# A change to a kernel

A Trainium2 kernel in Tile. Each change is traced through the code before it is run; then its result is given, and at the end why.

## The inputs

From the reference program:

~~~python
D_MODEL = 1024
BATCH = 1
SEQ = 512
DEPTH = 2
DEC_BATCH = 1
DEC_SEQ = 64
PAST_LEN = 256
CHUNK = 64
N_META = 16
D_RNN = D_MODEL
N_RNN_BLOCKS = 8
RNN_BLOCK = D_RNN // N_RNN_BLOCKS
CONV_W = 4
LRU_C = 8.0
N_HEADS = 8
HEAD_DIM = D_MODEL // (2 * N_HEADS)
V_DIM = 2 * HEAD_DIM
QK_W = N_HEADS * 2 * HEAD_DIM
D_ATT = N_HEADS * V_DIM
IN_COLS = 2 * D_RNN + 2 * QK_W + 2 * D_ATT + 2 * D_MODEL
Q_BLOCK = 128
ROPE_THETA = 10000.0
EPS = 1e-6
kernel_name = "hawk_diffattn_gated_stream_step"
F32 = jnp.float32
_drawn_inputs = setup_inputs
def setup_inputs(seed: int = 0) -> dict:
    key = jax.random.key(seed)
    ks = jax.random.split(key, 32)
    def nrm(k, shape, scale):
        return jax.random.normal(k, shape, F32) * scale
    u = jax.random.uniform(ks[12], (DEPTH, D_RNN), F32, 0.9, 0.999)
    return {
        "x_prompt": nrm(ks[0], (BATCH, SEQ, D_MODEL), 1.0),
        "x_sample": nrm(ks[1], (DEC_BATCH, DEC_SEQ, D_MODEL), 1.0),
        "cache_k": nrm(ks[2], (DEPTH, DEC_BATCH, PAST_LEN, N_HEADS, 2, HEAD_DIM), 1.0),
        "cache_v": nrm(ks[3], (DEPTH, DEC_BATCH, PAST_LEN, N_HEADS, V_DIM), 1.0),
        "state_conv": nrm(ks[4], (DEPTH, DEC_BATCH, CONV_W - 1, D_RNN), 1.0),
        "state_rnn": nrm(ks[5], (DEPTH, DEC_BATCH, D_RNN), 0.5),
        "meta_tokens": nrm(ks[6], (N_META, D_MODEL), 1.0),
        "norm_w": 1.0 + nrm(ks[7], (DEPTH, D_MODEL), 0.01),
        "w_in": nrm(ks[8], (DEPTH, D_MODEL, IN_COLS), D_MODEL ** -0.5),
        "conv_w": nrm(ks[9], (DEPTH, CONV_W, D_RNN), CONV_W ** -0.5),
        "conv_b": nrm(ks[10], (DEPTH, D_RNN), 0.01),
        "w_rg": nrm(ks[11], (DEPTH, N_RNN_BLOCKS, RNN_BLOCK, RNN_BLOCK), RNN_BLOCK ** -0.5),
        "b_rg": nrm(ks[13], (DEPTH, D_RNN), 0.01),
        "w_ig": nrm(ks[14], (DEPTH, N_RNN_BLOCKS, RNN_BLOCK, RNN_BLOCK), RNN_BLOCK ** -0.5),
        "b_ig": nrm(ks[15], (DEPTH, D_RNN), 0.01),
        "lru_lambda": jnp.log(u) - jnp.log1p(-u),
        "lambda_q1": nrm(ks[16], (DEPTH, HEAD_DIM), 0.1),
        "lambda_k1": nrm(ks[17], (DEPTH, HEAD_DIM), 0.1),
        "lambda_q2": nrm(ks[18], (DEPTH, HEAD_DIM), 0.1),
        "lambda_k2": nrm(ks[19], (DEPTH, HEAD_DIM), 0.1),
        "subln_w": 1.0 + nrm(ks[20], (DEPTH, V_DIM), 0.01),
        "w_proj_rnn": nrm(ks[21], (DEPTH, D_RNN, D_MODEL), D_RNN ** -0.5),
        "w_proj_att": nrm(ks[22], (DEPTH, D_ATT, D_MODEL), D_ATT ** -0.5),
        "w_out": nrm(ks[23], (DEPTH, D_MODEL, D_MODEL), D_MODEL ** -0.5),
        "final_norm_w": 1.0 + nrm(ks[24], (D_MODEL,), 0.01),
    }
def setup_inputs(seed=0):
    import zlib
    import numpy as np
    out = dict(_drawn_inputs(seed))
    spreads = {}
    factors = {'norm_w': 4.846,
     'b_rg': 8.0,
     'b_ig': 8.0,
     'lambda_q2': 2.682,
     'lambda_k2': 8.0,
     'subln_w': 8.0,
     'final_norm_w': 32.409,
     'cache_k': 8.0,
     'cache_v': 8.0,
     'conv_b': 4.622}
    for name, (base, spread) in spreads.items():
        noise = np.random.default_rng([zlib.crc32(name.encode()), seed]).standard_normal(out[name].shape)
        drawn = base * np.exp(spread * noise) if base else spread * noise
        out[name] = __import__('jax').numpy.asarray(drawn.astype(out[name].dtype))
    for name, factor in factors.items():
        out[name] = (out[name] * factor).astype(out[name].dtype)
    return out
~~~

## The kernel

This version passes the check below.

~~~python
import math
from contextlib import ExitStack
import numpy as np
import concourse.bass as bass
import concourse.tile as tile
from concourse import mybir
from concourse._compat import with_exitstack
import concourse._compat as _compat
def _warn_once_fixed(msg, *args, **kwargs):
    kwargs.pop("level", None)
    pass
_compat.warn_once_per_call_stack = _warn_once_fixed
_compat.log.warn_once_per_call_stack = _warn_once_fixed
try:
    import concourse.bass as _b
    _b.log.warn_once_per_call_stack = _warn_once_fixed
except Exception:
    pass
FT = mybir.dt.float32
FR = mybir.dt.float32r
BF = mybir.dt.bfloat16
I32 = mybir.dt.int32
AF = mybir.ActivationFunctionType
OP = mybir.AluOpType
AX = mybir.AxisListType
D = 1024
DEPTH = 2
NS, NM, NF = 64, 16, 512
T = NS + NM + NF
PAST = 256
NH = 8
KT = 8
EPS = 1e-6
XR, ZR, QO, KO, VO, ZA, GR, GA = [i * 1024 for i in range(8)]
TW = 596
ARENA = 46
POOL_LO = {("Z", 0), ("Z", 1), ("A", 0)}
MASKED = -3.0e38
def f32(ap):
    return ap.bitcast(FT)
def type_segments(l, c0, n):
    bounds = ((0, 64, "S"), (64, 80, "M"), (80, T, "F")) if l == 0 else ((0, 16, "M"), (16, 80, "S"), (80, T, "F"))
    out = []
    for a, b, t in bounds:
        lo, hi = max(a, c0), min(b, c0 + n)
        if lo < hi:
            out.append((lo, hi - lo, t, lo - a))
    return out
CANON = {"S": 0, "M": 64, "F": 80}
def canon_segments(l, c0, n):
    if l == 0:
        return [(c0, n, c0)]
    return [(a, m, CANON[t] + i) for a, m, t, i in type_segments(l, c0, n)]
def order_rnn():
    return ("ga0 ga1 ga2 ga3 ga4 ga5 ga6 ga7 xr0 zr0 xr1 zr1 xr2 zr2 xr3 zr3 xr4 zr4 pa0 pa1 xr5 zr5 pa2 "
            "xr6 zr6 pa3 xr7 zr7 pa4 pa5 pa6 pa7").split()
def block_order(l):
    out = [f"{x}{h}" for h in range(NH) for x in "ABVZ"] + order_rnn()
    for nm in ("gr", "pr") + (("out",) if l < DEPTH - 1 else ("outa", "outb")):
        out += [f"{nm}{j}" for j in range(KT)]
    return out
BLOCKS = [(l, nm) for l in range(DEPTH) for nm in block_order(0)]
@with_exitstack
def tile_kernel(ctx, tc, I, O):
    nc = tc.nc
    V, S, P, PE, SY = nc.vector, nc.scalar, nc.gpsimd, nc.tensor, nc.sync
    ctx.enter_context(tc.manual_schedule())
    def pool(name, **kw):
        return tc.tile_pool(name=name, bufs=1, reuse_waits="tile", **kw)
    cn = ctx.enter_context(pool("cn"))
    wp = ctx.enter_context(pool("wp"))
    sm = ctx.enter_context(pool("sm"))
    ar = ctx.enter_context(pool("ar"))
    dr = ctx.enter_context(tc.tile_pool(name="dr", bufs=1, space=bass.MemoryType.DRAM))
    ps = ctx.enter_context(pool("ps", space=bass.MemoryType.PSUM))
    def blk(name, dt=FT, w=T):
        return ar.tile([128, w], dt, name=name, tag="blk", bufs=ARENA)
    def ps_d():
        return ps.tile([128, 512], FT, name="pd", bufs=2)
    def ps_t():
        return ps.tile([128, 512], FT, name="pt", bufs=3)
    def ps_s():
        return ps.tile([128, 2, 512], FT, name="pss")
    def ps_o():
        return ps.tile([128, 512], FT, name="po")
    def small(name, n, dt=FT, bufs=2):
        return sm.tile([128, n], dt, name=name, bufs=bufs)
    seq, index = [], {}
    def add(key, *loads):
        index[key] = len(seq)
        seq.append(loads)
    for l in range(DEPTH):
        for nm in block_order(l):
            add((l, nm), I["w"][BLOCKS.index((l, nm.replace("outa", "out").replace("outb", "out")))])
    names = {n: k for k, n in index.items()}
    stg, wt = {}, {}
    def wdma(n):
        if n < len(seq):
            stg[n] = []
            for src in seq[n]:
                t = wp.tile([128, KT, 128], FT, name="stg", bufs=4)
                SY.dma_start(t, src)
                stg[n].append(t)
    def wparts(piece):
        n, q = divmod(piece, 2)
        k = slice(4 * q, 4 * q + 4)
        yield stg[n][0][:, k], wt[n][0][:, k], wt[n][1][:, k]
    def whi(piece):
        n, q = divmod(piece, 2)
        if n < len(seq):
            if q == 0:
                wt[n] = [wp.tile([128, KT, 128], FR, name=x, bufs=3) for x in ("wh", "wl")]
            for src, hi, lo in wparts(piece):
                S.activation(hi, src, AF.Copy)
    def wlo(piece, E=V):
        if piece < 2 * len(seq):
            for src, hi, lo in wparts(piece):
                E.tensor_tensor(lo, src, f32(hi), op=OP.subtract)
    deferred = []
    def later(f):
        deferred.append(f)
    def flush():
        fs = deferred[:]
        deferred.clear()
        for f in fs:
            f()
    def after_units(n, f):
        later(f if n == 1 else lambda: after_units(n - 1, f))
    active = []
    def step():
        for g in list(active):
            try:
                next(g)
            except StopIteration:
                active.remove(g)
    upto = {}
    def ahead(f, last, *x):
        for i in range(upto[f], last + 1):
            f(i, *x)
        upto[f] = max(upto[f], last + 1)
    def dense(key, xs, evac, cols, hook=None, banks=(ps_d, ps_d)):
        n = index[key]
        single = len(cols) == 1
        ahead(wdma, n + 3 + single)
        wh, wl = wt[n]
        xh, xl = xs
        for hf, (c0, m) in enumerate(cols):
            p = banks[hf]()
            i = 0
            for k in range(KT):
                for a, b in ((wh, xh), (wh, xl), (wl, xh)):
                    PE.matmul(p[:, :m], a[:, k], b[k][:, c0:c0 + m], start=(i == 0), stop=(i == 23))
                    i += 1
            flush()
            if hook:
                hook(hf)
            evac(hf, c0, m, p)
            step()
            if single:
                ahead(whi, 2 * n + 5)
            ahead(wlo, 2 * n + (5 if single else hf + 3), P if (key[1][0], hf) in POOL_LO and key[1][1] != "0" else V)
            ahead(whi, 2 * n + (6 if single else hf + 4))
        del wt[n]
    ALL = [(0, 296), (296, 296)]
    def live(l):
        return ALL if l == 0 else [(16, 288), (304, 288)]
    prm = cn.tile([128, 218], FT, name="prm")
    S.dma_start(prm[:, :16], I["prm"][:, :16])
    ones = cn.tile([128, 128], FT, name="ones")
    V.memset(ones, 1.0)
    xk = [blk("xk") for _ in range(KT)]
    for n in range(2):
        stg[n] = [wp.tile([128, KT, 128], FT, name="stg", bufs=4)]
    for k in range(KT):
        if k % 2 == 0:
            SY.dma_start(stg[0][0][:, k:k + 2], seq[0][0][:, k:k + 2])
        SY.dma_start(xk[k], I["x"][k])
        if k % 2 == 0:
            SY.dma_start(stg[1][0][:, k:k + 2], seq[1][0][:, k:k + 2])
    wdma(2)
    ident = cn.tile([128, 128], FT, name="ident")
    SY.dma_start(ident, I["ident"])
    wdma(3)
    rcs = cn.tile([128, 2, T], FT, name="rcs")
    rc, rs = rcs[:, 0], rcs[:, 1]
    rb = cn.tile([128, T], FT, name="rb")
    def load_rope(l, q):
        q.dma_start(rcs, I["rope"][l])
    load_rope(0, SY)
    SY.dma_start(prm[:, 16:], I["prm"][:, 16:])
    lamin = blk("lamin", w=512).rearrange("p (a l d) -> p a l d", a=4, l=DEPTH)
    SY.dma_start(lamin, bass.AP(tensor=I["lam"].tensor, offset=I["lam"].offset, ap=[[0, 128], [1, 512]]))
    msk = cn.tile([128, 416], BF, name="msk")
    SY.dma_start(msk, I["msk"])
    MAGIC = 0x5F3759DF
    def rsqrt(x, n, E=V):
        y = small("ny", 8)[:, :n]
        a = small("na", 8)[:, :n]
        b = small("nb", 8)[:, :n]
        E.tensor_scalar(y.bitcast(I32), x.bitcast(I32), -0.5, float(MAGIC), op0=OP.mult, op1=OP.add)
        E.tensor_scalar(b, x, -0.5, None, op0=OP.mult)
        for _ in range(3):
            E.tensor_tensor(a, y, y, op=OP.mult)
            E.tensor_tensor(a, a, b, op=OP.mult)
            if E is V:
                E.scalar_tensor_tensor(y, a, 1.5, y, op0=OP.add, op1=OP.mult)
            else:
                E.tensor_scalar(a, a, 1.5, None, op0=OP.add)
                E.tensor_tensor(y, y, a, op=OP.mult)
        return y
    TILES = [(80 + 128 * i, 128) for i in range(4)] + [(0, 80)]
    def rstd(ss, n=5, E=V):
        v = small("v5", 5)[:, :n]
        E.tensor_scalar(v, ss, 1.0 / D, EPS, op0=OP.mult, op1=OP.add)
        return rsqrt(v, n, E)
    def sums(xs, tiles, p=None, between=None):
        p = p or ps_t()
        for t, (c, n) in enumerate(tiles):
            for i, x in enumerate(xs):
                PE.matmul(p[:n, t:t + 1], x[:, c:c + n], ones[:, 0:1], start=(i == 0), stop=(i == len(xs) - 1))
        full = [t for t, (c, n) in enumerate(tiles) if n == 128]
        assert full == list(range(len(full)))
        if len(full) == len(tiles):
            return rstd(p[:, :len(tiles)], len(tiles))
        ss = small("ssl", 5)[:, :len(tiles)]
        V.memset(ss, 1.0)
        V.tensor_copy(ss[:, :len(full)], p[:, :len(full)])
        for t in range(len(full), len(tiles)):
            n = tiles[t][1]
            V.tensor_copy(ss[:n, t:t + 1], p[:n, t:t + 1])
        if between:
            between()
        return rstd(ss, len(tiles))
    def set_rb(y, E=V, pm=None):
        pf = ps_t()
        pm = (pm or ps_t())[:, 128:208]
        for t, (c, n) in enumerate(TILES):
            dg = sm.tile([128, 128], FT, name="dg", bufs=3)
            E.tensor_scalar(dg[:n, :n], ident[:n, :n], y[:n, t:t + 1], None, op0=OP.mult)
            p = pf[:, 128 * t:128 * t + 128] if t < 4 else pm[:, :n]
            PE.matmul(p, ones[:n, :], dg[:n, :n], start=True, stop=True)
            if t == 1:
                S.activation(rb[:, 80:336], pf[:, :256], AF.Copy)
        S.activation(rb[:, 336:], pf[:, 256:], AF.Copy)
        S.activation(rb[:, :80], pm[:, :80], AF.Copy)
    def scale_rope():
        V.tensor_tensor(rc, rc, rb, op=OP.mult)
        V.tensor_tensor(rs, rs, rb, op=OP.mult)
    hsp = [[I["x"][k] for k in range(KT)], dr.tile([KT, 128, T], FT, name="hsp1")]
    hb = cn.tile([128, 32], FT, name="hb")
    spc = cn.tile([128, 2, 16], FT, name="spc")
    lm = cn.tile([128, 8], FT, name="lm")
    def norm_w(l, j): return prm[:, 8 * l + j:8 * l + j + 1]
    def conv_w(l, k, j): return prm[:, 16 + 32 * l + 8 * k + j:16 + 32 * l + 8 * k + j + 1]
    def conv_b(l, j): return prm[:, 80 + 8 * l + j:80 + 8 * l + j + 1]
    def state_rnn(l, j): return prm[:, 144 + 8 * l + j:144 + 8 * l + j + 1]
    def state_conv(l, k, j): return prm[:, 160 + 24 * l + 8 * k + j:160 + 24 * l + 8 * k + j + 1]
    def half_brg(l, j): return hb[:, 8 * l + j:8 * l + j + 1]
    def half_big(l, j): return hb[:, 16 + 8 * l + j:16 + 8 * l + j + 1]
    def sp_m4(l, j): return spc[:, 0, 8 * l + j:8 * l + j + 1]
    def sp_p2(l, j): return spc[:, 1, 8 * l + j:8 * l + j + 1]
    def neg_lam(l): return lm[:, 4 + l:5 + l]
    def sub_w(l): return lm[:, 6 + l:7 + l]
    lam_init = [0.8 - 0.6 * math.exp(-0.3 * l) for l in range(DEPTH)]
    def parameter_steps():
        yield
        lsc = blk("lsc", w=64)
        for l in range(DEPTH):
            for c in range(2):
                V.scalar_tensor_tensor(lsc, lamin[:, 2 * c, l], 1.0, lamin[:, 2 * c + 1, l], op0=OP.mult, op1=OP.mult,
                                       accum_out=lm[:, 2 * c + l:2 * c + l + 1])
        sp = blk("sp", w=64).rearrange("p (a b) -> p a b", a=4)
        lamb = prm[:, 128:144]
        S.activation(lm[:, 0:4], lm[:, 0:4], AF.Exp)
        S.activation(sp[:, 0], lamb, AF.Abs)
        S.activation(sp[:, 0], sp[:, 0], AF.Exp, scale=-1.0)
        P.tensor_tensor(lm[:, 4:6], lm[:, 2:4], lm[:, 0:2], op=OP.subtract)
        for l in range(DEPTH):
            P.tensor_scalar(lm[:, 4 + l:5 + l], lm[:, 4 + l:5 + l], -lam_init[l], None, op0=OP.add)
            P.tensor_scalar(lm[:, 6 + l:7 + l], prm[:, 208 + l:209 + l], 0.5 * (1.0 - lam_init[l]), None, op0=OP.mult)
        for _ in range(8):
            yield
        V.tensor_scalar(sp[:, 1], sp[:, 0], 2.0, None, op0=OP.add)
        V.reciprocal(sp[:, 1], sp[:, 1])
        V.tensor_tensor(sp[:, 0], sp[:, 0], sp[:, 1], op=OP.mult)
        yield
        V.tensor_tensor(sp[:, 1], sp[:, 0], sp[:, 0], op=OP.mult)
        V.tensor_scalar(sp[:, 2], sp[:, 1], 2.0 / 17, 2.0 / 15, op0=OP.mult, op1=OP.add)
        for c in (13, 11, 9, 7, 5, 3, 1):
            yield
            V.tensor_tensor(sp[:, 2], sp[:, 2], sp[:, 1], op=OP.mult)
            V.tensor_scalar(sp[:, 2], sp[:, 2], 2.0 / c, None, op0=OP.add)
        yield
        V.tensor_tensor(sp[:, 2], sp[:, 2], sp[:, 0], op=OP.mult)
        V.tensor_scalar(sp[:, 3], lamb, -1.0, 0.0, op0=OP.mult, op1=OP.max)
        V.tensor_tensor(sp[:, 2], sp[:, 2], sp[:, 3], op=OP.add)
        yield
        V.tensor_scalar(spc[:, 0], sp[:, 2], -4.0, None, op0=OP.mult)
        V.tensor_scalar(spc[:, 1], sp[:, 2], 2.0, None, op0=OP.mult)
        V.tensor_scalar(hb, prm[:, 96:128], 0.5, None, op0=OP.mult)
    def split(x, c0=0, name="s", hi_in=None, lo_in=None):
        hi, lo = (hi_in or blk)(name + "h", FR), (lo_in or blk)(name + "l", FR)
        S.activation(hi[:, c0:], x[:, c0:], AF.Copy)
        later(lambda: V.tensor_tensor(lo[:, c0:], x[:, c0:], f32(hi[:, c0:]), op=OP.subtract))
        return hi, lo
    hwh, hwl = [blk("hwh", FR) for _ in range(KT)], [blk("hwl", FR) for _ in range(KT)]
    first, second = [ps_d(), ps_d()], ps_s()
    banks = [first, [second[:, 0], second[:, 1]]]
    idle = sm.tile([128, 1], FT, name="idle")
    S.activation(idle, ones[:, :1], AF.Copy)
    po = ps_o()
    for _ in range(10):
        PE.matmul(po[:, :128], ones, ones, start=True, stop=True)
    acc0 = blk("acc")
    for n in range(2):
        wt[n] = [wp.tile([128, KT, 128], FR, name=x, bufs=3) for x in ("wh", "wl")]
    def first_parts(n, k):
        kk = slice(k, k + 2)
        S.activation(wt[n][0][:, kk], stg[n][0][:, kk], AF.Copy)
        V.tensor_tensor(wt[n][1][:, kk], stg[n][0][:, kk], f32(wt[n][0][:, kk]), op=OP.subtract)
    def third_parts():
        wlo(4)
        wlo(5, P)
    for k in range(KT):
        if k % 2 == 0:
            first_parts(0, k)
        S.activation(hwh[k], xk[k], AF.Copy, scale=norm_w(0, k))
        V.scalar_tensor_tensor(hwl[k], xk[k], norm_w(0, k), f32(hwh[k]), op0=OP.mult, op1=OP.subtract)
        if k % 2 == 0:
            first_parts(1, k)
        sq = acc0 if k == 0 else blk("sq")
        S.activation(sq, xk[k], AF.Square)
        if 0 < k < KT - 1:
            P.tensor_tensor(acc0, acc0, sq, op=OP.add)
        if k == KT - 1:
            whi(4)
            whi(5)
            pm0 = ps_t()
            y0 = sums([acc0, sq], TILES, pm0, third_parts)
        for n in range(2):
            for i, (a, b) in enumerate(((0, hwh), (0, hwl), (1, hwh))):
                for hf, (c0, m) in enumerate(ALL):
                    PE.matmul(banks[n][hf][:, :m], wt[n][a][:, k], b[k][:, c0:c0 + m], start=(k == 0 and i == 0),
                              stop=(k == KT - 1 and i == 2))
    xk = None
    del wt[0], wt[1]
    wdma(4)
    upto.update({wdma: 5, wlo: 6, whi: 6})
    def head_steps(l, h, at, shared, QF, KF, kcv, vT, gate, oa):
        AM, qlz, vt, vm = shared
        n_keys = 336 if l == 0 else 320
        kc, cv = kcv[:, :PAST], kcv[:, PAST:].rearrange("p (t e) -> p t e", t=2)
        ks = [at.tile([128, PAST + T], FR, name=f"ks{c}") for c in range(2)]
        qs = [blk(f"qs{c}", FR) for c in range(2)]
        a, b = slice(0, 64), slice(64, 128)
        for c, own in enumerate((a, b)):
            S.activation(ks[c][own, :PAST], kc[own], AF.Copy)
        def cache_lows():
            V.tensor_tensor(ks[0][b, :PAST], kc[a], f32(ks[0][a, :PAST]), op=OP.subtract)
            V.tensor_tensor(ks[1][a, :PAST], kc[b], f32(ks[1][b, :PAST]), op=OP.subtract)
        later(cache_lows)
        yield
        def build(c):
            own, oth = (a, b) if c == 0 else (b, a)
            S.activation(ks[c][own, PAST:], KF[own, :T], AF.Copy)
            S.activation(qs[c][own], QF[own, :T], AF.Copy, scale=0.125)
            S.activation(qs[c][oth], QF[own, :T], AF.Copy, scale=0.125)
            def lows():
                V.tensor_tensor(ks[c][oth, PAST:], KF[own, :T], f32(ks[c][own, PAST:]), op=OP.subtract)
                V.scalar_tensor_tensor(qlz[c][own], QF[own, :T], 0.125, f32(qs[c][own]), op0=OP.mult, op1=OP.subtract)
            later(lows)
        Z = at.tile([128, 2, 5], FT, name="Z", bufs=2)
        ss = at.tile([128, 5], FT, name="ss", bufs=2)
        P.memset(Z, 1.0)
        P.memset(ss, 1.0)
        AT, PT, pcs = {}, {}, {}
        def scores(p, slot, c, q0, nq, k0, n, mask):
            nn = max(n, 256)
            PE.matmul(p[:nq, slot, :nn], qs[c][:, q0:q0 + nq], ks[c][:, k0:k0 + nn], start=True, stop=False)
            if mask == "S":
                PE.matmul(p[:nq, slot, :n], msk[:, :80], msk[:, 80:80 + n], start=False, stop=False)
            PE.matmul(p[:nq, slot, :nn], qlz[c][:, q0:q0 + nq], ks[c][:, k0:k0 + nn], start=False, stop=True)
        def combine(i, nq, n):
            rz = at.tile([128, 1], FT, name="rz", bufs=2)
            V.reciprocal(rz[:nq], Z[:nq, 1, i:i + 1])
            V.scalar_tensor_tensor(rz[:nq], rz[:nq], neg_lam(l)[:nq], Z[:nq, 0, i:i + 1], op0=OP.mult, op1=OP.mult)
            AT[i] = blk("AT")
            if i == 4:
                P.memset(AT[i][:, n:384], 0.0)
            p0, p1 = pcs[i, 0], pcs[i, 1]
            V.scalar_tensor_tensor(AT[i][:nq, :n], p1[:nq, :n], rz[:nq], p0[:nq, :n], op0=OP.mult, op1=OP.add)
            if i < 4:
                later(lambda: S.activation(AM[:, i, :NM], AT[i][:, :NM], AF.Copy))
        def S_step(i, c=None):
            if i < 4:
                q0, nq, k0, n, mask = 80 + 128 * i, 128, PAST + 64, 16 + 128 * (i + 1), "F"
            else:
                q0, nq, k0, n, mask = 0, 80, 0, n_keys, "S" if l == 0 else None
            p = ps_s()
            nm = at.tile([128, 2], FT, name="nm", bufs=2)
            if c is None:
                for cc in range(2):
                    scores(p, cc, cc, q0, nq, k0, n, mask)
                if mask == "F":
                    V.memset(p[:64, :, n - 64:n], MASKED)
                V.tensor_reduce(nm[:nq], p[:nq, :, :n], axis=AX.X, op=OP.max, negate=True)
                for cc in range(2):
                    pcs[i, cc] = blk("P")
                    S.activation(pcs[i, cc][:nq, :n], p[:nq, cc, :n], AF.Exp, bias=nm[:nq, cc:cc + 1],
                                 accum_out=Z[:nq, cc, i:i + 1])
                later(lambda: combine(i, nq, n))
            else:
                scores(p, 0, c, q0, nq, k0, 264, None)
                scores(p, 1, c, q0, nq, k0 + 264, 264, None)
                V.memset(p[:64, 1, 200:264], MASKED)
                V.tensor_reduce(nm[:, :1], p[:, :, :264], axis=AX.XY, op=OP.max, negate=True)
                pcs[i, c] = blk("P")
                S.activation(pcs[i, c][:, :528].rearrange("p (a b) -> p a b", a=2), p[:, :, :264], AF.Exp,
                             bias=nm[:, :1], accum_out=Z[:, c, i:i + 1])
                if c == 1:
                    later(lambda: combine(i, 128, 528))
        def T_step(i):
            n = 128 * (i + 1)
            V.transpose(AB[:, 2 * i * (i + 1):2 * (i + 1) * (i + 2)].rearrange("p a b -> p (a b)"), AT[i][:, 16:16 + n])
        def T_sample():
            A = AT[4]
            pa = ps_t()
            for j in range(3):
                PE.transpose(pa[:, 80 * j:80 * j + 80], A[:80, 128 * j:128 * (j + 1)], ident[:80, :80])
            PT[4] = at.tile([128, 3, 80], FT, name="PT4")
            S.activation(PT[4].rearrange("p a b -> p (a b)"), pa[:, :240], AF.Copy)
        def PV_step(i, p):
            nq = 128 if i < 4 else 80
            if i < 4:
                j0 = i * (i + 1) // 2
                o = p[:, :128]
                PE.matmul(o, PM, vm[:, i], start=True, stop=False)
                for j in range(i + 1):
                    PE.matmul(o, PT[0][:, j0 + j], vt[:, j], start=False, stop=(j == i))
            else:
                t = PT[4]
                for j in range(2):
                    PE.matmul(p[:nq, :128], t[:, j], cv[:, j], start=(j == 0), stop=False)
                PE.matmul(p[:nq, :128], t[:, 2], vt[:, 4], start=False, stop=True)
            S.activation(oraw[:nq, i], p[:nq, :128], AF.Copy)
            sq = at.tile([128, 128], FT, name="sq")
            S.activation(sq[:nq], oraw[:nq, i], AF.Square, accum_out=ss[:nq, i:i + 1])
        build(0)
        yield
        build(1)
        yield
        S_step(3, 0)
        yield
        S_step(3, 1)
        kv = at.tile([128, 19, 32], FT, name="kv")
        kvd = dr.tile([608, 128], FT, name=f"kv{l}{h}")
        V.transpose(kv.rearrange("p a b -> p (a b)"), vT)
        SY.dma_start(O["new_k"][l, h], KF[:, :T])
        SY.dma_start(O["new_v"][l, h], vT[:, :T])
        yield
        S_step(2)
        yield
        for g in range(4):
            r = slice(32 * g, 32 * g + 32)
            SY.dma_start(kvd.rearrange("(b i) c -> i b c", i=32)[:, :, r], kv[r])
        S_step(1)
        AB = at.tile([128, 40, 32], FT, name="AB")
        T_step(3)
        yield
        S_step(0)
        T_step(2)
        yield
        SY.dma_start(vt[:, 0:4], kvd[80:T].rearrange("(j p) e -> p j e", p=128))
        SY.dma_start(vt[:80, 4], kvd[:80])
        for i in range(4):
            SY.dma_start(vm[32 * i:32 * i + NM, i], kvd[64:80])
        S_step(4)
        T_step(1)
        yield
        T_step(0)
        yield
        PM = at.tile([128, 128], FT, name="PM")
        pm = ps_t()
        PE.transpose(pm[:, :128], AM.rearrange("p a b -> p (a b)"), ident)
        S.activation(PM, pm[:, :128], AF.Copy)
        pd = dr.tile([32, 40, 4, 32], FT, name=f"pd{l}{h}")
        for g in range(4):
            SY.dma_start(pd[:, :, g], AB[32 * g:32 * g + 32])
        T_sample()
        yield
        PT[0] = at.tile([128, 10, 128], FT, name="PT")
        for g in range(4):
            SY.dma_start(PT[0][32 * g:32 * g + 32], pd.rearrange("r (j m) q t -> r j m (q t)", m=4)[:, :, g])
        yield
        yield
        yield
        oraw = at.tile([128, 5, 128], FT, name="oraw")
        P.memset(oraw[64:, 4], 0.0)
        PV_step(3, ps_o())
        PV_step(2, ps_t())
        yield
        PV_step(1, ps_o())
        PV_step(0, ps_t())
        yield
        PV_step(4, ps_t())
        rz0 = at.tile([128, 5], FT, name="rz0", bufs=2)
        V.reciprocal(rz0, Z[:, 0])
        yield
        v = at.tile([128, 5], FT, name="vv", bufs=2)
        P.tensor_tensor(v, ss, rz0, op=OP.mult)
        P.tensor_tensor(v, v, rz0, op=OP.mult)
        P.tensor_scalar(v, v, 1.0 / 128, EPS, op0=OP.mult, op1=OP.add)
        y = rsqrt(v, 5, P)
        P.tensor_tensor(y, y, rz0, op=OP.mult)
        yield
        on = oraw
        P.tensor_tensor(on[:, 0:4], oraw[:, 0:4], y[:, 0:4].unsqueeze(2).to_broadcast([128, 4, 128]), op=OP.mult)
        P.tensor_scalar(on[:80, 4], oraw[:80, 4], y[:80, 4:5], None, op0=OP.mult)
        yield
        yield
        yield
        ob = at.tile([128, 20, 32], FT, name="ob")
        V.transpose(ob.rearrange("p a b -> p (a b)"), on.rearrange("p a b -> p (a b)"))
        yield
        od = dr.tile([32, 20, 4, 32], FT, name=f"od{l}{h}")
        for g in range(4):
            SY.dma_start(od[:, :, g], ob[32 * g:32 * g + 32])
        yield
        zg = gate()
        o = oa[h] = blk("oa")
        c0 = 0 if l == 0 else 16
        ov = od.rearrange("r (i a) q t -> r i a (q t)", a=4)
        for g in range(4):
            SY.dma_start(o[32 * g:32 * g + 32, 80:].rearrange("r (i t) -> r i t", t=128), ov[:, :4, g])
        SY.dma_start(o[:, c0:80], ov[:, 4, :, :80 - c0].rearrange("r a t -> a r t"))
        yield
        yield
        V.scalar_tensor_tensor(o[:, c0:], o[:, c0:], sub_w(l), zg[:, c0:], op0=OP.mult, op1=OP.mult)
    def head(l, h, at, shared, hw, oa, hook, after):
        kcv = at.tile([128, 512], FT, name="kcv", bufs=3)
        SY.dma_start(kcv, I["cache"][l, h])
        vT, zt, zg = [None] * 3
        xc, xs, QK = {}, {}, {}
        def evac_qk(x):
            def evac(hf, c0, m, p):
                if hf == 0:
                    xc[x], xs[x] = blk("xc", w=608), blk("xs")
                for a, n, cc in canon_segments(l, c0, m):
                    V.tensor_tensor(xc[x][:, cc:cc + n], p[:, a - c0:a - c0 + n], rc[:, a:a + n], op=OP.mult)
                    V.tensor_tensor(xs[x][:, cc:cc + n], p[:, a - c0:a - c0 + n], rs[:, a:a + n], op=OP.mult)
                if hf == 1:
                    after_units(1, swap)
            def swap():
                r = blk("xr")
                for g in range(4):
                    SY.dma_start(r[32 * (g ^ 1):32 * (g ^ 1) + 32, :T], xs[x][32 * g:32 * g + 32, :T])
                P.memset(xc[x][:, T:], 0.0)
                def rotated():
                    QK[x] = xc[x]
                    P.tensor_tensor(xc[x][:, :T], xc[x][:, :T], r[:, :T], op=OP.add)
                after_units(1, rotated)
            return evac
        evac_a, evac_b = evac_qk(0), evac_qk(1)
        def evac_v(hf, c0, m, p):
            nonlocal vT
            if hf == 0:
                vT = blk("vT", w=608)
                P.memset(vT[:, T:], 0.0)
            for a, n, cc in canon_segments(l, c0, m):
                V.tensor_tensor(vT[:, cc:cc + n], p[:, a - c0:a - c0 + n], rb[:, a:a + n], op=OP.mult)
        def evac_z(hf, c0, m, p):
            nonlocal zt, zg
            if hf == 0:
                zt, zg = blk("zt"), blk("zg")
            silu(zt, zg, c0, m, p)
        if l == 0 and h == 0:
            def rb_now(hf):
                if hf == 0:
                    set_rb(y0, V, pm0)
                    ahead(whi, 7)
                    ahead(wlo, 6)
                    active.append(parameter_steps())
                else:
                    scale_rope()
            dense((l, f"V{h}"), hw, evac_v, ALL, rb_now, (ps_o, ps_t))
            for i, (c0, m) in enumerate(ALL):
                evac_a(i, c0, m, banks[0][i])
            for i, (c0, m) in enumerate(ALL):
                evac_b(i, c0, m, banks[1][i])
        elif hook:
            held = []
            def hold(hf, c0, m, p):
                held.append((hf, c0, m, p))
            def evac_ab(hf, c0, m, p):
                hold(hf, c0, m, p)
                if hf == 0:
                    after()
                    for x in held[:2]:
                        evac_a(*x)
                else:
                    for x in held[2:]:
                        evac_b(*x)
            dense((l, f"A{h}"), hw, hold, ALL, hook)
            two = ps_s()
            dense((l, f"B{h}"), hw, evac_ab, ALL, None, (lambda: two[:, 0], lambda: two[:, 1]))
            dense((l, f"V{h}"), hw, evac_v, ALL)
        else:
            dense((l, f"A{h}"), hw, evac_a, ALL)
            dense((l, f"B{h}"), hw, evac_b, ALL)
            dense((l, f"V{h}"), hw, evac_v, ALL)
        def evac_zs(hf, *x):
            evac_z(hf, *x)
            if hf == 1:
                active.append(head_steps(l, h, at, shared, QK[0], QK[1], kcv, vT, lambda: zg, oa))
        dense((l, f"Z{h}"), hw, evac_zs, live(l), None, (ps_o, ps_t) if l == 0 and h == 0 else (ps_d, ps_d))
    def silu(zt, zg, c0, m, p):
        cs = slice(c0, c0 + m)
        V.tensor_tensor(zt[:, cs], p[:, :m], rb[:, cs], op=OP.mult)
        S.activation(zg[:, cs], zt[:, cs], AF.Tanh, scale=0.5)
        later(lambda: V.scalar_tensor_tensor(zg[:, cs], zg[:, cs], 1.0, zt[:, cs], op0=OP.add, op1=OP.mult))
    def rnn_steps(l, j, xb, zg, orr, NSt, rp):
        def rblk(name, dt=FT):
            return rp.tile([128, TW], dt, name=name, tag="r", bufs=9)
        gw = rp.tile([128, 2, 128], FT, name="gw", bufs=2)
        SY.dma_start(gw, I["gw"][l, j])
        xc = rblk("xc")
        P.tensor_scalar(xc, xb[:, 0:TW], conv_w(l, 0, j), conv_b(l, j), op0=OP.mult, op1=OP.add)
        P.tensor_copy(NSt[:, 0, j:24:8], xb[:, 528:531])
        P.tensor_copy(NSt[:, 1, j:24:8], xb[:, 595:598])
        for k in range(1, 4):
            yield
            V.scalar_tensor_tensor(xc, xb[:, k:k + TW], conv_w(l, k, j), xc, op0=OP.mult, op1=OP.add)
        yield
        gh = rp.tile([128, 2, 128], FR, name="gh", bufs=2)
        gl = rp.tile([128, 2, 128], FR, name="gl", bufs=2)
        xh, xl = rblk("xh", FR), rblk("xl", FR)
        S.activation(xh, xc, AF.Copy)
        S.activation(gh, gw, AF.Copy)
        P.tensor_tensor(gl, gw, f32(gh), op=OP.subtract)
        yield
        V.tensor_tensor(xl, xc, f32(xh), op=OP.subtract)
        yield
        tg = []
        for g, bias in ((0, half_brg(l, j)), (1, half_big(l, j))):
            p = ps_s()
            for i, (w, x) in enumerate(((gh, xh), (gh, xl), (gl, xh))):
                for hf in range(2):
                    PE.matmul(p[:, hf, :298], w[:, g], x[:, 298 * hf:298 * hf + 298], start=(i == 0), stop=(i == 2))
            t = rblk(f"tg{g}")
            S.activation(t.rearrange("p (a b) -> p a b", a=2), p[:, :, :298], AF.Tanh, bias=bias, scale=0.5)
            tg.append(t)
            yield
        v, u = tg
        e, q, a = rblk("e"), rblk("q"), v
        S.activation(e, v, AF.Exp, bias=sp_m4(l, j), scale=sp_m4(l, j))
        S.activation(v, v, AF.Tanh, bias=sp_p2(l, j), scale=sp_p2(l, j))
        S.activation(q, v, AF.Sqrt)
        V.scalar_tensor_tensor(u, u, 1.0, xc, op0=OP.add, op1=OP.mult)
        yield
        V.scalar_tensor_tensor(a, e, 1.0, v, op0=OP.add, op1=OP.mult)
        P.tensor_scalar(a, a, -1.0, 1.0, op0=OP.mult, op1=OP.add)
        yield
        V.scalar_tensor_tensor(e, e, 1.0, q, op0=OP.add, op1=OP.mult)
        yield
        V.scalar_tensor_tensor(u, e, 0.5, u, op0=OP.mult, op1=OP.mult)
        hs = e
        yield
        V.tensor_tensor_scan(hs[:, 0:528], a[:, 0:528], u[:, 0:528], 0.0, op0=OP.mult, op1=OP.add)
        V.tensor_tensor_scan(hs[:, 531:595], a[:, 531:595], u[:, 531:595], state_rnn(l, j), op0=OP.mult, op1=OP.add)
        P.tensor_copy(NSt[:, 0, 24 + j:25 + j], hs[:, 527:528])
        P.tensor_copy(NSt[:, 1, 24 + j:25 + j], hs[:, 594:595])
        yield
        o = orr[j] = rp.tile([128, T], FT, name="or", bufs=4) if j < 4 else blk("or")
        for c, n, t0 in (((0, 64, 531), (64, 528, 0)) if l == 0 else ((16, 64, 531), (80, 512, 16))):
            V.scalar_tensor_tensor(o[:, c:c + n], hs[:, t0:t0 + n], 0.5, zg[:, c:c + n], op0=OP.mult, op1=OP.mult)
    def split_steps(xs, out, c0, name, per=1, elsewhere=()):
        for i in range(KT):
            out[i] = split(xs[i], c0, name, *elsewhere[2 * i:2 * i + 2])
            xs[i] = None
            if i % per == per - 1:
                yield
    hw = (hwh, hwl)
    hook = after = None
    for l in range(DEPTH):
        last = l == DEPTH - 1
        lc0 = 0 if l == 0 else 16
        oa, orr = [None] * KT, [None] * KT
        oas, ors = [None] * KT, [None] * KT
        ats = ExitStack()
        at = ats.enter_context(pool(f"at{l}"))
        AM = at.tile([128, 4, 32], FT, name="AM")
        qlz = [at.tile([128, T], FR, name=f"qlz{c}") for c in range(2)]
        vt = at.tile([128, 5, 128], FT, name="vt")
        vm = at.tile([128, 4, 128], FT, name="vm")
        for x in (AM, f32(qlz[0][64:]), f32(qlz[1][:64]), vt[64:, 4], vm):
            P.memset(x, 0.0)
        shared = (AM, qlz, vt, vm)
        for h in range(NH):
            head(l, h, at, shared, hw, oa, hook, after)
            hook = after = None
        tga = [None] * KT
        ready, rp, rps = [], None, ExitStack()
        NSt = None
        def chains():
            done, since = 0, 99
            while done < KT:
                since += 1
                if ready and since >= 4:
                    active.append(rnn_steps(l, *ready.pop(0), orr, NSt, rp))
                    done, since = done + 1, 0
                yield
        for nm in order_rnn():
            j = int(nm[2:])
            if nm.startswith("ga"):
                def evac(hf, c0, m, p):
                    if hf == 0:
                        tga[j] = blk("tg")
                    cs = slice(c0, c0 + m)
                    V.tensor_tensor(tga[j][:, cs], p[:, :m], rb[:, cs], op=OP.mult)
                    S.activation(tga[j][:, cs], tga[j][:, cs], AF.Tanh, scale=0.5)
                dense((l, nm), hw, evac, live(l))
            elif nm.startswith("pa"):
                if nm == "pa0":
                    assert all(x is not None for x in oas)
                    flush()
                    oax = ([x[0] for x in oas], [x[1] for x in oas])
                    oas = None
                def evac(hf, c0, m, p):
                    cs = slice(c0, c0 + m)
                    V.scalar_tensor_tensor(tga[j][:, cs], tga[j][:, cs], 1.0, p[:, :m], op0=OP.add, op1=OP.mult)
                dense((l, nm), oax, evac, live(l))
            elif nm.startswith("xr"):
                base = {"M": 3, "F": 19, "S": 534}
                xb = blk("xb", w=600)
                P.memset(xb[:, 0:3], 0.0)
                P.memset(xb[:, 598:600], 0.0)
                for k in range(3):
                    P.tensor_copy(xb[:, 531 + k:532 + k], state_conv(l, k, j))
                def evac(hf, c0, m, p):
                    for a, n, ty, i in type_segments(l, c0, m):
                        V.tensor_tensor(xb[:, base[ty] + i:base[ty] + i + n], p[:, a - c0:a - c0 + n], rb[:, a:a + n],
                                        op=OP.mult)
                dense((l, nm), hw, evac, ALL)
            else:
                zt, zg = None, None
                def evac(hf, c0, m, p):
                    nonlocal_z(hf)
                    silu(zz[0], zz[1], c0, m, p)
                zz = [None, None]
                def nonlocal_z(hf):
                    if hf == 0:
                        zz[0], zz[1] = blk("zt"), blk("zg")
                dense((l, nm), hw, evac, live(l))
                ready.append((j, xb, zz[1]))
            if rp is None and not active:
                ats.close()
                rp = rps.enter_context(pool(f"rp{l}"))
                NSt = rp.tile([128, 2, 32], FT, name="NSt")
                active.append(chains())
                active.append(split_steps(oa, oas, lc0, "oa", 1, [
                    lambda n, dt, i=i: rp.tile([128, T], dt, name=f"{n}{i}") for i in range(3)]))
        del oax
        tgr = [None] * KT
        stage = 0
        for j in range(KT):
            def evac(hf, c0, m, p):
                if hf == 0:
                    tgr[j] = blk("tg")
                cs = slice(c0, c0 + m)
                V.tensor_tensor(tgr[j][:, cs], p[:, :m], rb[:, cs], op=OP.mult)
                S.activation(tgr[j][:, cs], tgr[j][:, cs], AF.Tanh, scale=0.5)
            dense((l, f"gr{j}"), hw, evac, live(l))
            if stage == 0 and not active:
                stage = 1
                SY.dma_start(O["states"][l], NSt)
                active.append(split_steps(orr, ors, lc0, "or", 2, [
                    lambda n, dt: rp.tile([128, TW], dt, name=n, tag="r", bufs=9)[:, :T]] * 8))
        assert stage == 1
        assert not active
        flush()
        orx = ([x[0] for x in ors], [x[1] for x in ors])
        mh, ml = [], []
        for j in range(KT):
            def evac(hf, c0, m, p):
                if hf == 0:
                    mh.append(blk("mh", FR))
                    ml.append(blk("ml", FR))
                cs = slice(c0, c0 + m)
                x, y = tgr[j], tga[j]
                V.scalar_tensor_tensor(x[:, cs], x[:, cs], 1.0, p[:, :m], op0=OP.add, op1=OP.mult)
                V.tensor_tensor(y[:, cs], x[:, cs], y[:, cs], op=OP.add)
                S.activation(mh[j][:, cs], y[:, cs], AF.Copy, scale=0.5)
                lo = (lambda y, hi, lo: lambda: V.scalar_tensor_tensor(lo, y, 0.5, f32(hi), op0=OP.mult, op1=OP.subtract))(
                    y[:, cs], mh[j][:, cs], ml[j][:, cs])
                later(lo)
            dense((l, f"pr{j}"), orx, evac, live(l))
        flush()
        rps.close()
        acc = blk("acc")
        if not last:
            load_rope(l + 1, SY)
        hos = {}
        def load_h(part, j):
            if j == KT:
                part, j = part + 1, 0
            if part < (2 if last else 1):
                hos[part, j] = blk("ho")
                c0, m = ((16, 320), (336, 256))[part] if last else (0, T)
                SY.dma_start(hos[part, j][:, c0:c0 + m], hsp[l][j][:, c0:c0 + m])
        load_h(0, 0)
        if not last:
            hwh, hwl = [], []
            for j in range(KT):
                load_h(0, j + 1)
                hn = blk("hn")
                def evac(hf, c0, m, p):
                    place = {"S": 16, "M": 0, "F": 80}
                    for a, n, ty, i in type_segments(0, c0, m):
                        d = place[ty] + i
                        V.tensor_tensor(hn[:, d:d + n], p[:, a - c0:a - c0 + n], hos[0, j][:, a:a + n], op=OP.add)
                    if hf == 0:
                        hwh.append(blk("hwh", FR))
                        hwl.append(blk("hwl", FR))
                    cs = slice(c0, c0 + m)
                    S.activation(hwh[j][:, cs], hn[:, cs], AF.Copy, scale=norm_w(l + 1, j))
                    lo = (lambda lo, x, hi, j: lambda: V.scalar_tensor_tensor(
                        lo, x, norm_w(l + 1, j), f32(hi), op0=OP.mult, op1=OP.subtract))(
                        hwl[j][:, cs], hn[:, cs], hwh[j][:, cs], j)
                    later(lo)
                    if hf == 1:
                        SY.dma_start(hsp[l + 1][j], hn)
                        if j == 0:
                            S.activation(acc, hn, AF.Square)
                        else:
                            sq = blk("sq")
                            S.activation(sq, hn, AF.Square)
                            (P if j < KT - 1 else V).tensor_tensor(acc, acc, sq, op=OP.add)
                dense((l, f"out{j}"), (mh, ml), evac, ALL)
            flush()
            hw = (hwh, hwl)
            yy = []
            def after():
                set_rb(yy[0])
                scale_rope()
            def hook(hf, acc=acc):
                if hf == 0:
                    yy.append(sums([acc], TILES))
        else:
            fin = ctx.enter_context(pool("fin"))
            Y = fin.tile([128, 5, D], FT, name="Y")
            fw = prm[:, 210:218]
            parts = [(16, 320, [(0, 80), (1, 208), (4, 16)]), (336, 256, [(2, 336), (3, 464)])]
            def to_tokens(j, x, tiles):
                p = ps_t()
                for i, (t, c) in enumerate(tiles):
                    n = 64 if t == 4 else 128
                    PE.transpose(p[:n, 128 * i:128 * (i + 1)], x[:, c:c + n], ident)
                t = tiles[0][0]
                S.activation(Y[:, t:t + 2, 128 * j:128 * (j + 1)], p[:, :256].rearrange("p (a b) -> p a b", b=128), AF.Copy)
                if len(tiles) == 3:
                    V.tensor_copy(Y[:64, 4, 128 * j:128 * (j + 1)], p[:64, 256:384])
            def token_step(j, x, tiles):
                to_tokens(j, x, tiles)
                yield
            def scale_out(t, y, i, E, q, c):
                n = 64 if t == 4 else 128
                if E is S:
                    S.activation(Y[:n, t, c], Y[:n, t, c], AF.Copy, scale=y[:n, i:i + 1])
                else:
                    E.tensor_scalar(Y[:n, t, c], Y[:n, t, c], y[:n, i:i + 1], None, op0=OP.mult)
                dst = O["y_prompt"][0, 128 * t:128 * (t + 1), c] if t < 4 else O["y_sample"][0][:, c]
                q.dma_start(dst, Y[:n, t, c])
            def first_out(xs, tiles):
                yield
                y = sums(xs, [(c, 64 if t == 4 else 128) for t, c in tiles])
                yield
                for i, (t, c) in enumerate(tiles):
                    scale_out(t, y, i, V, SY, slice(0, D))
                    yield
            for part, (c0, m, tiles) in enumerate(parts):
                acc = blk("acc")
                xs = [acc]
                for j in range(KT):
                    load_h(part, j + 1)
                    hn, hx = blk("hn"), blk("hx")
                    def evac(hf, c0, m, p):
                        cs = slice(c0, c0 + m)
                        V.tensor_tensor(hn[:, cs], p[:, :m], hos[part, j][:, cs], op=OP.add)
                        V.tensor_scalar(hx[:, cs], hn[:, cs], fw[:, j:j + 1], None, op0=OP.mult)
                        if j == 0:
                            S.activation(acc[:, cs], hn[:, cs], AF.Square)
                        else:
                            sq = blk("sq")
                            S.activation(sq[:, cs], hn[:, cs], AF.Square)
                            if j < KT - 1:
                                P.tensor_tensor(acc[:, cs], acc[:, cs], sq[:, cs], op=OP.add)
                            else:
                                xs.append(sq)
                    dense((l, f"out{'ab'[part]}{j}"), (mh, ml), evac, [(c0, m)])
                    if part == 0 or j < KT - 1:
                        active.append(token_step(j, hx, tiles))
                if part == 0:
                    active.append(first_out(xs, tiles))
            y = sums(xs, [(c, 128) for t, c in tiles])
            to_tokens(KT - 1, hx, tiles)
            for g in range(2):
                c = slice(512 * g, 512 * g + 512)
                scale_out(2, y, 0, V, SY, c)
                scale_out(3, y, 1, S, P, c)
_OUTS = [("y_prompt", (1, 512, 1024)), ("y_sample", (1, 64, 1024)), ("new_k", (DEPTH, NH, 128, T)),
         ("new_v", (DEPTH, NH, 128, T)), ("states", (DEPTH, 128, 2, 32))]
def _constants():
    half = 32
    inv = (np.float32(1.0) / np.power(np.float32(10000.0), np.arange(half, dtype=np.float32) / np.float32(half),
                                      dtype=np.float32)).astype(np.float32)
    pos = np.concatenate([NM + PAST + np.arange(NS), np.arange(NM + NF)]).astype(np.float32)
    ang = (inv[:, None] * pos[None, :]).astype(np.float32)
    rope = np.stack([np.tile(np.cos(ang), (4, 1)), np.tile(np.sin(ang), (4, 1))]).astype(np.float32)
    rope[1].reshape(2, 2, 32, -1)[:, 1] *= np.float32(-1.0)
    order = np.concatenate([np.arange(NS, NS + NM), np.arange(NS), np.arange(NS + NM, T)])
    rope = np.stack([rope, rope[:, :, order]]).transpose(0, 2, 1, 3)
    msk = np.zeros((128, 416), np.float32)
    msk[0, 0:64] = -3.0e38
    msk[1, 64:80] = -3.0e38
    msk[0, 80 + 320:80 + 336] = 1.0
    msk[1, 80:80 + 320] = 1.0
    return {"ident": np.eye(128, dtype=np.float32), "rope": rope, "msk": msk.astype(mybir.dt.np(BF))}
def _layout(inputs):
    x = {k: np.asarray(v) for k, v in inputs.items()}
    def channels(a):
        return a.reshape(-1, 8, 128).transpose(2, 0, 1).reshape(128, -1)
    def block(l, nm):
        j = int(nm[-1])
        src = {"pa": "w_proj_att", "pr": "w_proj_rnn", "ou": "w_out"}.get(nm[:2], "w_in")
        base = {"A": QO, "B": KO, "V": VO, "Z": ZA, "ga": GA, "xr": XR, "zr": ZR, "gr": GR}.get(nm[:-1], 0)
        c = base + 128 * j
        return x[src][l][:, c:c + 128].reshape(KT, 128, 128).transpose(1, 0, 2)
    tokens = np.concatenate([x["x_sample"][0], x["meta_tokens"], x["x_prompt"][0]])
    ck = x["cache_k"][:, 0].transpose(0, 2, 3, 4, 1).reshape(DEPTH, NH, 128, PAST)
    cv = x["cache_v"][:, 0].transpose(0, 2, 1, 3).reshape(DEPTH, NH, 2, 128, 128).transpose(0, 1, 3, 2, 4)
    prm = [channels(x[n]) for n in ("norm_w", "conv_w", "conv_b", "b_rg", "b_ig", "lru_lambda", "state_rnn", "state_conv")]
    return {
        "x": tokens.T.reshape(KT, 128, T),
        "w": np.stack([block(l, nm) for l, nm in BLOCKS]),
        "cache": np.concatenate([ck, cv.reshape(DEPTH, NH, 128, 256)], axis=3),
        "prm": np.concatenate(prm + [x["subln_w"].T, channels(x["final_norm_w"])], axis=1),
        "gw": np.stack([x["w_rg"], x["w_ig"]], axis=3),
        "lam": np.stack([x[n] for n in ("lambda_q1", "lambda_k1", "lambda_q2", "lambda_k2")]).reshape(1, -1),
    }
def kernel(**inputs):
    import concourse.bacc as bacc
    from concourse.bass_utils import run_bass_kernel_spmd as run
    nc = bacc.Bacc("TRN2", target_bir_lowering=False, num_devices=1)
    arrays, I, O = {}, {}, {}
    data = _layout(inputs)
    data.update(_constants())
    for name, a in data.items():
        a = np.ascontiguousarray(a)
        arrays[f"in_{name}_dram"] = a
        I[name] = nc.dram_tensor(f"in_{name}_dram", a.shape, mybir.dt.from_np(a.dtype), kind="ExternalInput").ap()
    for name, shape in _OUTS:
        O[name] = nc.dram_tensor(f"out_{name}_dram", shape, FT, kind="ExternalOutput").ap()
    with tile.TileContext(nc) as tc:
        tile_kernel(tc, I, O)
    r = run(nc, [arrays], core_ids=[0])
    o = {name: r.results[0][f"out_{name}_dram"].reshape(shape) for name, shape in _OUTS}
    tokens = {n: o[n].transpose(0, 3, 1, 2)[:, None] for n in ("new_k", "new_v")}
    states = o["states"][..., :24].reshape(DEPTH, 128, 2, 3, KT).transpose(2, 0, 3, 4, 1).reshape(2, DEPTH, 1, 3, 1024)
    ends = o["states"][..., 24:].transpose(2, 0, 3, 1).reshape(2, DEPTH, 1, 1024)
    out = [o["y_prompt"], o["y_sample"]]
    for t, c in enumerate((slice(NS, T), slice(0, NS))):
        k, v = tokens["new_k"][:, :, c], tokens["new_v"][:, :, c]
        out += [k.reshape(k.shape[:4] + (2, 64)), v, states[t], ends[t]]
    return tuple(np.ascontiguousarray(a) for a in out)
~~~

## The check

Each version is built for the chip and then run in the instruction-level simulator with its race detector on. The run must end, and the outputs must be finite and agree with the reference within bounds. A version can fail by a data race, a semaphore race, a deadlock, NaN or inf, wrong values, a read of memory that it has not written, or a refusal by the build. The simulator fills memory that was never written with NaN and refuses most reads of bytes that still belong to an earlier tile. Tile gives a tile its slot at its first write; tiles of one tag take their slots in the order in which the code first writes them, while other ready work may be reordered; a deadlock over slots is found when the kernel is built.

## Change 1, to the kernel above

~~~diff
--- before.py
+++ after.py
@@ -155,10 +155,13 @@
             if hook:
                 hook(hf)
             evac(hf, c0, m, p)
+            E = P if (key[1][0], hf) in POOL_LO and key[1][1] != "0" else V
+            if E is P:
+                ahead(wlo, 2 * n + (5 if single else hf + 3), P)
             step()
             if single:
                 ahead(whi, 2 * n + 5)
-            ahead(wlo, 2 * n + (5 if single else hf + 3), P if (key[1][0], hf) in POOL_LO and key[1][1] != "0" else V)
+            ahead(wlo, 2 * n + (5 if single else hf + 3))
             ahead(whi, 2 * n + (6 if single else hf + 4))
         del wt[n]
     ALL = [(0, 296), (296, 296)]
@@ -451,6 +454,7 @@
         yield
         S_step(3, 0)
         yield
+        yield
         S_step(3, 1)
         kv = at.tile([128, 19, 32], FT, name="kv")
         kvd = dr.tile([608, 128], FT, name=f"kv{l}{h}")
@@ -493,16 +497,15 @@
             SY.dma_start(PT[0][32 * g:32 * g + 32], pd.rearrange("r (j m) q t -> r j m (q t)", m=4)[:, :, g])
         yield
         yield
-        yield
         oraw = at.tile([128, 5, 128], FT, name="oraw")
         P.memset(oraw[64:, 4], 0.0)
+        PV_step(4, ps_t())
+        yield
         PV_step(3, ps_o())
         PV_step(2, ps_t())
         yield
         PV_step(1, ps_o())
         PV_step(0, ps_t())
-        yield
-        PV_step(4, ps_t())
         rz0 = at.tile([128, 5], FT, name="rz0", bufs=2)
         V.reciprocal(rz0, Z[:, 0])
         yield
@@ -516,7 +519,6 @@
         on = oraw
         P.tensor_tensor(on[:, 0:4], oraw[:, 0:4], y[:, 0:4].unsqueeze(2).to_broadcast([128, 4, 128]), op=OP.mult)
         P.tensor_scalar(on[:80, 4], oraw[:80, 4], y[:80, 4:5], None, op0=OP.mult)
-        yield
         yield
         yield
         ob = at.tile([128, 20, 32], FT, name="ob")
~~~

### Trace

1. Hunks.
- H1 (`dense`): for POOL_LO keys the GpSimd `wlo` is issued before `step()`. The later `ahead(wlo, ...)` loses its engine argument. Touches `wl`, `stg`, `upto[wlo]`.
- H2: one more `yield` between `S_step(3, 0)` and `S_step(3, 1)`. Shifts `pss`, `kv`, `AB`, `PM`, `pd`, `PT`, the shared `vt`, `vm`, `AM`.
- H3: one `yield` dropped before `oraw`. `PV_step(4)` moves first, then (3,2), then (1,0) with `rz0`. Touches `po`, `pt`, `oraw`, `ss`.
- H4: one `yield` dropped before `ob`.

2. H1. After the early call `upto[wlo]` is `2n+hf+4`, so the second `ahead` has an empty range. With `E` equal to V the default `E=V` of `wlo` applies. Is `hi` written first? For hf=0, piece 2n+3 was covered by `whi` up to 2(n-1)+5 = 2n+3. For hf=1, piece 2n+4 was covered at hf=0. The operands are all in SBUF, which is legal for GpSimd. `wlo` allocates nothing and first writes `wl` in the same piece order. Closed.

3. Timeline. Each `dense` half calls `step()` once, so there are 8 steps per head. `head_steps(h)` is appended in `evac_zs` at hf=1 and runs segment 1 in that same step. Segment s of head h coincides with s-8 of head h+1 and s-16 of head h+2, the older head first.

Old segments: 1 cache, 2-3 build, 4 S(3,0), 5 S(3,1)+kv, 6 S2, 7 kvd+S1+T3, 8 S0+T2, 9 vt/vm+S4+T1, 10 T0, 11 PM/pd/T_sample, 12 PT, 13-14 empty, 15 PV3,2, 16 PV1,0, 17 PV4+rz0, 18 v, 19 on, 20-21 empty, 22 ob, 23 od, 24 oa, 25 empty, 26 final.

New segments: 5 empty, 6 S(3,1), 7 S2, 8 S1+T3, 9 S0+T2, 10 vt/vm+S4+T1, 11 T0, 12 PM, 13 PT, 14 empty, 15 PV4, 16 PV3,2, 17 PV1,0+rz0, 18 v, 19 on, 20 empty, 21 ob, 22 od, 23 oa, 24 empty, 25 final. The chain is one step shorter.

4. Deferred `combine`. `flush()` runs once per half before `step()`, so `later` work from segment s runs before s+1.
- `combine(3)` is deferred at 6, and T3 reads `AT[3]` at 8.
- S2 at 7 precedes T2 at 9. S1 at 8 precedes T1 at 10. S0 at 9 precedes T0 at 11.
- `combine(0)` runs before 10 and its `AM` copy before 11. The `AM` transpose is at 12.
- `AT[4]` exists before 11, and `T_sample` is at 12.

All relative gaps are unchanged.

5. Shared tiles across heads. Can head h+1 overwrite data that head h still needs?
- `qlz`: h+1 writes `qlz[0]` in `lows`, flushed between its segments 2 and 3, which is between h's 10 and 11. Head h's last read is `S_step(4)` at 10, issued earlier. This holds with no step to spare. `build(0)` of h+1 in the same step follows h's segment in `active`.
- `ks` (bufs=1): h+1 allocates `ks0` and `ks1` at its segment 1, which is h's segment 9, and writes `S.activation(ks[c][own, :PAST], ...)`. In the old code h's last reader, S4, came at 9, just before. In the new code S4 of h comes at 10, after the allocation and first write of the next `ks`.

6. Following `ks`. The tag has one slot, so h+1's ScalarE copy at step 9 waits for the release of h's `ks`. That release needs h's S4 matmuls, issued at step 10. The kernel runs under `tc.manual_schedule()`; the printed lines do not show whether it keeps issue order per engine. The stated rule allows other ready work to be reordered. Two cases follow.

7. In-order case. ScalarE blocks at the `ks` copy. TensorE must run the `dense` half of A(h+2) hf=0 and then the S4 `scores` into `ps_s()`.
- `pss` needs S0's `Exp`, issued at segment 9 before the copy, so it is free.
- A's `wh` pieces: at Z hf=1 (index n) `whi` 2n+5 follows the step, but A (n+1) uses pieces 2n+2 and 2n+3, issued earlier.
- A's `pd` slot was freed by VectorE's `evac_z` of Z hf=0.
- S4's matmuls read `qs`, `ks`, `qlz` and `msk`, all written long before.

TensorE therefore reaches them, `ks` is released, and ScalarE resumes. No cycle closes, only a stall. In the reordering case the copy is postponed, and the S4 matmuls need nothing from it.

8. Other tags with few slots.
- `vt`/`vm`: h+1 writes them at h's 18, after the PV reads at 15-17.
- `AM`: h+1's first copy comes before its segment 8, which is h's 16, after the read at 12.
- `PM`, `PT4`: reallocated at h's 20. `PT`: at 21.
- `AB`: last read at 12, reallocated at 16. `kv`: read at 8, reallocated at 14.
- `oraw`: read at 21, reallocated at 23. `ob`: read at 22.
- `Z`, `ss` (bufs=2): h+2 takes the slot at h's 18, after h's `v` reads.

9. H3 operands. PV4 reads `PT[4]` (12), `cv`, and `vt[:, 4]` (10). The memset of `oraw[64:, 4]` precedes the `[:80]` write. `ss` is complete at 17.

10. Weighing. The arena holds `QF`, `KF`, `qs` and `vT` one step longer; the peak against 46 cannot be formed here. The riskiest access is h+1's write to `ks` issued before h's `S_step(4)`. It is closed by S4's `scores` needing no ScalarE work behind that copy. A deadlock over `ks` or `blk` is the leading risk. The forecast is a pass.

Verdict before the run: it passes the check (chance of passing: 57 in 100).

### Result

The version passed the check. It also gave the right result on a Trainium2 chip.

## Why change 1 passed

A near version deadlocked:

~~~text
DeadlockException: Deadlock detected!
Tile ss_1503 (needed by I-1505, InstMemset from kernel.py::378) is waiting for a slot of tag 'ss' (without tag= or offset=, a tile's tag is its name) of pool 'at0' (bufs=2); all of that tag's slots are held by ss_1013, ss_599.
If the tiles on a line above must be live at the same time, raise bufs= for their tag or give some of them another tag.
  line 967, in kernel: with tile.TileContext(nc) as tc:
~~~

From that version to this one:

~~~diff
--- before.py
+++ after.py
@@ -498,7 +498,8 @@
         yield
         yield
-        yield
         oraw = at.tile([128, 5, 128], FT, name="oraw")
         P.memset(oraw[64:, 4], 0.0)
+        PV_step(4, ps_t())
+        yield
         PV_step(3, ps_o())
         PV_step(2, ps_t())
@@ -506,6 +507,4 @@
         PV_step(1, ps_o())
         PV_step(0, ps_t())
-        yield
-        PV_step(4, ps_t())
         rz0 = at.tile([128, 5], FT, name="rz0", bufs=2)
         V.reciprocal(rz0, Z[:, 0])
@@ -521,5 +520,4 @@
         P.tensor_tensor(on[:, 0:4], oraw[:, 0:4], y[:, 0:4].unsqueeze(2).to_broadcast([128, 4, 128]), op=OP.mult)
         P.tensor_scalar(on[:80, 4], oraw[:80, 4], y[:80, 4:5], None, op0=OP.mult)
-        yield
         yield
         yield
@@ -542,5 +540,5 @@
         V.scalar_tensor_tensor(o[:, c0:], o[:, c0:], sub_w(l), zg[:, c0:], op0=OP.mult, op1=OP.mult)
     def head(l, h, at, shared, hw, oa, hook, after):
-        kcv = at.tile([128, 512], FT, name="kcv", bufs=4)
+        kcv = at.tile([128, 512], FT, name="kcv", bufs=3)
         SY.dma_start(kcv, I["cache"][l, h])
         vT, zt, zg = [None] * 3
~~~

The tag that the message names is `ss` (`bufs=2`). Count the stretches of `head_steps` between yields as segments. Heads start 8 steps apart, so head h+2 runs `P.memset(ss, 1.0)` in its segment 2, in the same step as head h's segment 18. It needs h's slot. The last reader of that slot, `P.tensor_tensor(v, ss, rz0, op=OP.mult)`, is also on GpSimd.

The `yield` added after `S_step(3, 0)` delays the rest of the chain by one segment. The `yield` dropped before `oraw` wins it back; the regrouped `PV_step` calls still take three segments: PV4 at 15, PV3 and PV2 at 16, PV1, PV0 and `rz0` at 17. The `v` read stays at 18, as in the original. `step()` walks `active` oldest first, so the read is issued before the memset, with no step to spare.

The near version kept that `yield` before `oraw`: PV3 and PV2 at 16, PV1 and PV0 at 17, PV4 with `rz0` at 18, `v` at 19. The memset was issued ahead of the read that frees its slot. The message shows the InstMemset of ss_1503 waiting on ss_1013 and ss_599, likely the third head waiting on the first two.

The rule comes from the code and the message: under `tc.manual_schedule()`, a slot's last reader must be issued before the same engine's first write of the tile that needs the slot. The build found that deadlock, so no program reached a chip.

The trace in hindsight. The forecast was right. Steps 3 and 8 decided it: "h+2 takes the slot at h's 18, after h's `v` reads". The segment numbers recount correctly.

Step 10 is false in "holds `QF` ... one step longer": `QF` is last read in the `lows` of `build(1)`, queued in segment 3, which did not move. Step 10 ranked `ks` riskiest; the near run deadlocked on `ss`.

Step 6 rested on the unprinted behaviour of `tc.manual_schedule()`. The near deadlock suggests issue order is kept per engine, so step 7's in-order case likely applies. The pass settles the `ks` and `blk` doubts. `kcv` went unchecked: `cv` is last read at 15, and head h+3 loads after 17.

To carry over. When yields are added, removed or moved in interleaved generators under `tc.manual_schedule()`, renumber the segments. For each tag with few `bufs`, check that a tile's last reader is issued before the first write of the tile that needs its slot when both are on one engine, and otherwise that the reader needs no work behind that write.
